# Reworked first-norm modulation path (row sums plus column matmuls) and a retimed schedule for attention, bias and modulation rows

A Trainium2 kernel in Tile, reviewed for correctness before it was run.

## The reference

~~~python
import math
import jax, jax.numpy as jnp
from jax import lax
import numpy as np
D_MODEL = 1024
BATCH = 1
SEQ = 256
DEPTH = 1
HEAD_DIM = 64
SB_HEADS = 8
MB_HEADS = 8
SB_WIDTH = SB_HEADS * HEAD_DIM
MB_WIDTH = MB_HEADS * HEAD_DIM
SB_QBLOCK = 128
MB_BLOCK = 256
MB_TOPK = 3
MB_QCHUNK = 64
REL_BUCKETS = 32
REL_MAX_DIST = 128
IN_WIDTH = 3 * SB_WIDTH + 3 * MB_WIDTH + 2 * D_MODEL
N_EXPERTS = 64
N_GROUPS = 8
TOPK_GROUPS = 4
TOPK_EXPERTS = 8
EXPERT_FF = 256
SHARED_FF = 256
ROUTED_SCALE = 2.5
MOE_ROW_BLOCK = 256
N_MOD = 6
EPS = 1e-6
NEG = -1e30
kernel_name = "hybrid_stickbreak_moba_moe_adaln"
def rms_norm(x, g):
    x32 = x.astype(jnp.float32)
    y = x32 * lax.rsqrt(jnp.mean(x32 * x32, axis=-1, keepdims=True) + EPS)
    return (y * g.astype(jnp.float32)).astype(x.dtype)
def modulate(h, shift, scale):
    return h * (1.0 + scale[:, None, :]) + shift[:, None, :]
def split_heads(t, n_heads):
    b, s, _ = t.shape
    return t.reshape(b, s, n_heads, HEAD_DIM).transpose(0, 2, 1, 3)
def merge_heads(t):
    b, h, s, d = t.shape
    return t.transpose(0, 2, 1, 3).reshape(b, s, h * d)
def t5_bucket(dist):
    n = jnp.maximum(dist, 0)
    max_exact = REL_BUCKETS // 2
    nf = jnp.maximum(n, 1).astype(jnp.float32)
    large = max_exact + (jnp.log(nf / max_exact) / math.log(REL_MAX_DIST / max_exact)
                         * (REL_BUCKETS - max_exact)).astype(jnp.int32)
    large = jnp.minimum(large, REL_BUCKETS - 1)
    return jnp.where(n < max_exact, n, large)
def stick_breaking_attention(q, k, v):
    s_len = q.shape[2]
    scale = HEAD_DIM ** -0.5
    outs = []
    for i in range(s_len // SB_QBLOCK):
        q0 = i * SB_QBLOCK
        kend = q0 + SB_QBLOCK
        qb = q[:, :, q0:kend]
        kb = k[:, :, :kend]
        vb = v[:, :, :kend]
        z = jnp.einsum('bhqd,bhkd->bhqk', qb, kb).astype(jnp.float32) * scale
        qpos = q0 + jnp.arange(SB_QBLOCK)
        kpos = jnp.arange(kend)
        past = kpos[None, :] < qpos[:, None]
        log_beta = jax.nn.log_sigmoid(z)
        log_rest = jnp.where(past, jax.nn.log_sigmoid(-z), 0.0)
        log_skip = lax.cumsum(log_rest, axis=3, reverse=True) - log_rest
        a = jnp.where(past, jnp.exp(log_beta + log_skip), 0.0)
        outs.append(jnp.einsum('bhqk,bhkd->bhqd', a.astype(v.dtype), vb))
    return jnp.concatenate(outs, axis=2)
def moba_attention(q, k, v, rel_bias):
    b, h, s_len, dh = q.shape
    nb = -(-s_len // MB_BLOCK)
    sp = nb * MB_BLOCK
    pad = ((0, 0), (0, 0), (0, sp - s_len), (0, 0))
    kp = jnp.pad(k, pad)
    vp = jnp.pad(v, pad)
    kblk = kp.reshape(b, h, nb, MB_BLOCK, dh)
    vblk = vp.reshape(b, h, nb, MB_BLOCK, dh)
    kbar = jnp.mean(kblk.astype(jnp.float32), axis=3)
    topk = min(MB_TOPK, nb)
    scale = dh ** -0.5
    bi = jnp.arange(b)[:, None, None, None]
    hi = jnp.arange(h)[None, :, None, None]
    hi5 = hi[..., None]
    offs = jnp.arange(MB_BLOCK)
    def chunk(ci):
        q0 = ci * MB_QCHUNK
        qc = lax.dynamic_slice_in_dim(q, q0, MB_QCHUNK, axis=2)
        qpos = q0 + jnp.arange(MB_QCHUNK)
        blk = q0 // MB_BLOCK
        gate = jnp.einsum('bhqd,bhnd->bhqn', qc.astype(jnp.float32), kbar)
        gate = jnp.where(jnp.arange(nb) < blk, gate, NEG)
        _, sel = lax.top_k(gate, topk)
        valid = sel < blk
        ksel = kblk[bi, hi, sel]
        vsel = vblk[bi, hi, sel]
        kpos_sel = sel[..., None] * MB_BLOCK + offs
        bias_sel = rel_bias[hi5, t5_bucket(qpos[:, None, None] - kpos_sel)]
        s_sel = jnp.einsum('bhqd,bhqjnd->bhqjn', qc, ksel).astype(jnp.float32) * scale + bias_sel
        s_sel = jnp.where(valid[..., None], s_sel, NEG).reshape(b, h, MB_QCHUNK, topk * MB_BLOCK)
        k_own = lax.dynamic_slice_in_dim(kp, blk * MB_BLOCK, MB_BLOCK, axis=2)
        v_own = lax.dynamic_slice_in_dim(vp, blk * MB_BLOCK, MB_BLOCK, axis=2)
        dist = qpos[:, None] - (blk * MB_BLOCK + offs)[None, :]
        s_own = jnp.einsum('bhqd,bhnd->bhqn', qc, k_own).astype(jnp.float32) * scale
        s_own = jnp.where(dist >= 0, s_own + rel_bias[:, t5_bucket(dist)], NEG)
        p = jax.nn.softmax(jnp.concatenate([s_sel, s_own], axis=-1), axis=-1)
        p_sel = p[..., :topk * MB_BLOCK].reshape(b, h, MB_QCHUNK, topk, MB_BLOCK)
        p_own = p[..., topk * MB_BLOCK:]
        return (jnp.einsum('bhqjn,bhqjnd->bhqd', p_sel.astype(v.dtype), vsel)
                + jnp.einsum('bhqn,bhnd->bhqd', p_own.astype(v.dtype), v_own))
    outs = lax.map(chunk, jnp.arange(s_len // MB_QCHUNK))
    return outs.transpose(1, 2, 0, 3, 4).reshape(b, h, s_len, dh)
def swiglu(x, w_gate, w_up, w_down):
    return (jax.nn.silu(x @ w_gate) * (x @ w_up)) @ w_down
def moe_ffn(xt, w_router, router_bias, w_gate_e, w_up_e, w_down_e, w_gate_sh, w_up_sh, w_down_sh):
    t = xt.shape[0]
    scores = jax.nn.sigmoid((xt @ w_router).astype(jnp.float32))
    choice = scores + router_bias.astype(jnp.float32)
    grp = choice.reshape(t, N_GROUPS, N_EXPERTS // N_GROUPS)
    grp_score = jnp.sum(lax.top_k(grp, 2)[0], axis=-1)
    _, gidx = lax.top_k(grp_score, TOPK_GROUPS)
    gmask = jnp.any(gidx[..., None] == jnp.arange(N_GROUPS), axis=1)
    emask = jnp.repeat(gmask, N_EXPERTS // N_GROUPS, axis=1)
    _, eidx = lax.top_k(jnp.where(emask, choice, NEG), TOPK_EXPERTS)
    wts = jnp.take_along_axis(scores, eidx, axis=1)
    wts = wts / jnp.sum(wts, axis=-1, keepdims=True) * ROUTED_SCALE
    n_assign = t * TOPK_EXPERTS
    e_flat = eidx.reshape(n_assign)
    tok_flat = jnp.repeat(jnp.arange(t, dtype=jnp.int32), TOPK_EXPERTS)
    w_flat = wts.reshape(n_assign)
    order = jnp.argsort(e_flat)
    e_s = e_flat[order]
    counts = jnp.bincount(e_flat, length=N_EXPERTS)
    start = jnp.cumsum(counts) - counts
    pcounts = (counts + MOE_ROW_BLOCK - 1) // MOE_ROW_BLOCK * MOE_ROW_BLOCK
    pend = jnp.cumsum(pcounts)
    pstart = pend - pcounts
    dest = pstart[e_s] + (jnp.arange(n_assign) - start[e_s])
    n_blk = -(-n_assign // MOE_ROW_BLOCK) + N_EXPERTS
    n_rows = n_blk * MOE_ROW_BLOCK
    tok_buf = jnp.zeros((n_rows,), jnp.int32).at[dest].set(tok_flat[order])
    w_buf = jnp.zeros((n_rows,), jnp.float32).at[dest].set(w_flat[order])
    blk_expert = jnp.minimum(
        jnp.searchsorted(pend, jnp.arange(n_blk) * MOE_ROW_BLOCK, side='right'), N_EXPERTS - 1)
    def body(acc, bidx):
        rows = lax.dynamic_slice_in_dim(tok_buf, bidx * MOE_ROW_BLOCK, MOE_ROW_BLOCK)
        wr = lax.dynamic_slice_in_dim(w_buf, bidx * MOE_ROW_BLOCK, MOE_ROW_BLOCK)
        e = blk_expert[bidx]
        ye = swiglu(xt[rows], w_gate_e[e], w_up_e[e], w_down_e[e]) * wr[:, None]
        return acc.at[rows].add(ye.astype(acc.dtype)), None
    routed, _ = lax.scan(body, jnp.zeros_like(xt), jnp.arange(n_blk))
    return routed + swiglu(xt, w_gate_sh, w_up_sh, w_down_sh)
def setup_inputs(seed: int = 0) -> dict:
    key = jax.random.key(seed)
    ks = jax.random.split(key, 24)
    f32 = jnp.float32
    L, D, E = DEPTH, D_MODEL, N_EXPERTS
    def nrm(k, shape, s):
        return jax.random.normal(k, shape, f32) * s
    return {
        "x": nrm(ks[0], (BATCH, SEQ, D), 1.0),
        "c": nrm(ks[1], (BATCH, D), 1.0),
        "norm1_g": 1.0 + nrm(ks[2], (L, D), 0.05),
        "norm2_g": 1.0 + nrm(ks[3], (L, D), 0.05),
        "w_ada": nrm(ks[4], (L, D, N_MOD * D), 0.5 * D ** -0.5),
        "b_ada": nrm(ks[5], (L, N_MOD * D), 0.02),
        "w_in": nrm(ks[6], (L, D, IN_WIDTH), D ** -0.5),
        "w_branch_sb": nrm(ks[7], (L, SB_WIDTH, D), SB_WIDTH ** -0.5),
        "w_branch_mb": nrm(ks[8], (L, MB_WIDTH, D), MB_WIDTH ** -0.5),
        "w_out": nrm(ks[9], (L, D, D), D ** -0.5),
        "w_router": nrm(ks[10], (L, D, E), D ** -0.5),
        "router_bias": nrm(ks[11], (L, E), 0.01),
        "w_gate_e": nrm(ks[12], (L, E, D, EXPERT_FF), D ** -0.5),
        "w_up_e": nrm(ks[13], (L, E, D, EXPERT_FF), D ** -0.5),
        "w_down_e": nrm(ks[14], (L, E, EXPERT_FF, D), EXPERT_FF ** -0.5),
        "w_gate_sh": nrm(ks[15], (L, D, SHARED_FF), D ** -0.5),
        "w_up_sh": nrm(ks[16], (L, D, SHARED_FF), D ** -0.5),
        "w_down_sh": nrm(ks[17], (L, SHARED_FF, D), SHARED_FF ** -0.5),
        "rel_bias": nrm(ks[18], (MB_HEADS, REL_BUCKETS), 0.5),
        "final_g": 1.0 + nrm(ks[19], (D,), 0.05),
    }
def reference(x, c, norm1_g, norm2_g, w_ada, b_ada, w_in, w_branch_sb, w_branch_mb, w_out,
              w_router, router_bias, w_gate_e, w_up_e, w_down_e, w_gate_sh, w_up_sh, w_down_sh,
              rel_bias, final_g):
    b, s, d = x.shape
    cuts = [SB_WIDTH, 2 * SB_WIDTH, 3 * SB_WIDTH,
            3 * SB_WIDTH + MB_WIDTH, 3 * SB_WIDTH + 2 * MB_WIDTH, 3 * SB_WIDTH + 3 * MB_WIDTH,
            3 * SB_WIDTH + 3 * MB_WIDTH + D_MODEL]
    for l in range(DEPTH):
        mod = jax.nn.silu(c) @ w_ada[l] + b_ada[l]
        shift1, scale1, gate1, shift2, scale2, gate2 = jnp.split(mod, N_MOD, axis=-1)
        h = modulate(rms_norm(x, norm1_g[l]), shift1, scale1)
        proj = h @ w_in[l]
        q_sb, k_sb, v_sb, q_mb, k_mb, v_mb, g_sb, g_mb = jnp.split(proj, cuts, axis=-1)
        o_sb = stick_breaking_attention(split_heads(q_sb, SB_HEADS), split_heads(k_sb, SB_HEADS),
                                        split_heads(v_sb, SB_HEADS))
        o_mb = moba_attention(split_heads(q_mb, MB_HEADS), split_heads(k_mb, MB_HEADS),
                              split_heads(v_mb, MB_HEADS), rel_bias)
        merged = (jax.nn.sigmoid(g_sb) * (merge_heads(o_sb) @ w_branch_sb[l])
                  + jax.nn.sigmoid(g_mb) * (merge_heads(o_mb) @ w_branch_mb[l]))
        x = x + gate1[:, None, :] * (merged @ w_out[l])
        h2 = modulate(rms_norm(x, norm2_g[l]), shift2, scale2)
        y = moe_ffn(h2.reshape(b * s, d), w_router[l], router_bias[l], w_gate_e[l], w_up_e[l],
                    w_down_e[l], w_gate_sh[l], w_up_sh[l], w_down_sh[l]).reshape(b, s, d)
        x = x + gate2[:, None, :] * y
    return rms_norm(x, final_g)
_drawn_inputs = setup_inputs
def setup_inputs(seed=0):
    import zlib
    import numpy as np
    out = dict(_drawn_inputs(seed))
    spreads = {}
    factors = {'norm1_g': 3.45}
    for name, (base, spread) in spreads.items():
        noise = np.random.default_rng([zlib.crc32(name.encode()), seed]).standard_normal(out[name].shape)
        drawn = base * np.exp(spread * noise) if base else spread * noise
        out[name] = __import__('jax').numpy.asarray(drawn.astype(out[name].dtype))
    for name, factor in factors.items():
        out[name] = (out[name] * factor).astype(out[name].dtype)
    return out
~~~

## The kernel before

This version passed the check below.

Parts that the change does not touch are left out, as marked.

~~~python
import math
from contextlib import ExitStack
import numpy as np
import concourse.bass as bass
import concourse.tile as tile
from concourse import mybir
from concourse._compat import with_exitstack
F32 = mybir.dt.float32
F32R = mybir.dt.float32r
BF = mybir.dt.bfloat16
I32 = mybir.dt.int32
U32 = mybir.dt.uint32
AF = mybir.ActivationFunctionType
OP = mybir.AluOpType
AX = mybir.AxisListType
PSUM = bass.MemoryType.PSUM
DRAM = bass.MemoryType.DRAM
D = 1024
NT = 2
NH = 8
DH = 64
NE = 64
FF = 256
EPS = 1e-6
NEG = -1e30
BUCKETS = 32
MAX_DIST = 128
RING = 7
LOOK = 7
SB_AT = ((8, 11, 13), (10, 12, 17), (14, 16, 21), (18, 20, 23))
MB_AT = ((22, 25, 27), (24, 27, 29), (28, 30, 33), (30, 33, 35))
BIAS_AT = (19, 19, 23, 25)
ROW_AT = tuple((3 + 4 * i, 3 + 4 * i, 3 + 4 * i, 5 + 4 * i) for i in range(8))
QK_AFTER = {0: (1, 1), 1: (2, 2), 3: (1, 1), 4: (2, 2)}
VALUES_AT = 10
SH_AT = 8
NFIX = 6
N128 = 4
N64 = 26
TILES = [(64, i) for i in range(0, NFIX, 2)]
_s = [(128, NFIX + i) for i in range(N128)]
_p = [(64, NFIX + N128 + i) for i in range(0, N64, 2)]
_q = [(32, NFIX + N128 + N64 + i) for i in range(0, NE - NFIX - N128 - N64, 4)]
_last = [_q.pop()]
while _s or _q:
    if _q:
        TILES.append(_q.pop(0))
    if _s:
        TILES.append(_s.pop(0))
TILES += _p + _last
CAP = [0] * NE
# ... lines 52 to 55 left out
C_ID, C_IOTA, C_PIO, C_KEY, C_END = 0, 128, 257, 264, 460
M_TRI, M_ONE, M_MASK, M_UST, M_END = 0, 128, 256, 640, 768
def shape_constants():
# ... lines 59 to 61 left out
    a[:, C_IOTA:C_IOTA + 129] = np.arange(129)
    for i, m in enumerate((32, 64, 128)):
        a[:, C_PIO + i] = p % m + 1
    e = np.arange(NE)
# ... lines 66 to 90 left out
def block_kernel(ctx: ExitStack, tc: tile.TileContext, x, c, norm1_g, norm2_g, w_ada, b_ada, w_in,
# ... lines 92 to 94 left out
    P = 128
    mm = nc.tensor.matmul
    EN = mybir.EngineType
    consts = ctx.enter_context(tc.tile_pool(name="consts", bufs=1))
    dram = ctx.enter_context(tc.tile_pool(name="dram", bufs=1, space=DRAM))
    wk = ctx.enter_context(tc.tile_pool(name="wk", bufs=1))
    ring = ["w8"] * RING
    SIZES = {"w8": RING, "whi": 2, "wlo": 2}
    def k8(tag, shape, dtype=F32):
        return wk.tile(shape, dtype, name=tag, tag=tag, bufs=SIZES.get(tag, 1))
    def w8():
        ring.append(ring.pop(0))
        return k8(ring[-1], [P, 2048])
    def join(*tags):
        ring[:0] = tags
    def small(parts=P, width=512, dtype=F32):
        return wk.tile([parts, width], dtype, name="mg", tag="mg", bufs=4)
    cT = consts.tile([P, 8], F32, name="cT")
    nc.scalar.dma_start(cT, c[0].rearrange("(p j) -> p j", j=8))
    ca = consts.tile([P, C_END], F32, name="ca")
    xs = k8("xs", [P, NT, D])
    wr = consts.tile([P, 8, NE], F32, name="wr")
    biasr = consts.tile([P, NE], F32, name="biasr")
    ident = ca[:, C_ID:C_ID + P]
    iota, iota1 = ca[:, C_IOTA:C_IOTA + P], ca[:, C_IOTA + 1:C_IOTA + 1 + P]
    slot_no = {m: ca[:, C_PIO + i:C_PIO + i + 1] for i, m in enumerate((32, 64, 128))}
    identb = consts.tile([P, P], BF, name="identb")
    ustb = consts.tile([P, P], BF, name="ustb")
    onesb = consts.tile([P, P], BF, name="onesb")
    epst = consts.tile([P, 1], F32, name="epst")
    nc.gpsimd.memset(epst, EPS)
    sr = k8("sr", [P, 2, D])
    g2r = k8("g2r", [P, 2, D])
    G2, shift2 = g2r[:, 0], g2r[:, 1]
    gate2 = consts.tile([P, D], F32, name="gate2")
    ss2 = consts.tile([P, 10], F32, name="ss2")
    def load_gu(wg, wu, h):
        w = w8().rearrange("p (g j f) -> p g j f", g=2, j=4)
        nc.sync.dma_start(w[:, 0], wg.rearrange("(p j) f -> p j f", j=8)[:, 4 * h:4 * h + 4])
        nc.sync.dma_start(w[:, 1], wu.rearrange("(p j) f -> p j f", j=8)[:, 4 * h:4 * h + 4])
        return [w[:, :, j, :] for j in range(4)]
    def load_dn(wd):
        w = w8().rearrange("p (j n) -> p j n", j=2)
        nc.sync.dma_start(w, wd.rearrange("(p j) n -> p j n", j=2))
        return w
    h2, h2v, hp3, r1 = [], [], [], []
    pc = ctx.enter_context(ExitStack())
    pc.enter_context(tc.manual_schedule(engines={EN.PE, EN.Activation, EN.DVE}))
    with ExitStack() as pa:
        ps = pa.enter_context(tc.tile_pool(name="ps", bufs=2, reuse_waits="tile", space=PSUM))
        def big():
            return ps.tile([P, 512], F32, name="big", tag="big", bufs=4)
        def att():
            return ps.tile([P, 512], F32, name="att", tag="att", bufs=4)
        views = {"ada": w_ada[0].rearrange("(p j) n -> p j n", j=8),
                 "in": w_in[0].rearrange("(j p) n -> p j n", p=P),
                 "sb": w_branch_sb[0].rearrange("(j p) n -> p j n", p=P),
                 "mb": w_branch_mb[0].rearrange("(j p) n -> p j n", p=P),
                 "out": w_out[0].rearrange("(j p) n -> p j n", p=P)}
        loaded, pair = {}, [None]
        def load(key):
            if key[0] == "x":
                nc.sync.dma_start(xs, x[0].rearrange("(t p) d -> p t d", p=P))
                return
            if key[0] == "ca":
                nc.sync.dma_start(ca, const_a)
                return
            if key[0] == "g2":
                nc.sync.dma_start(G2, norm2_g[0:1].to_broadcast([P, D]))
                return
            if key[0] == "cm":
                nc.sync.dma_start(cm, const_m)
                return
            if key[0] == "adaj":
                w = loaded[key] = w8().rearrange("p (g j n) -> p g j n", g=2, j=8)
                for g, n in enumerate((1, 0)):
                    o = D * n + 128 * key[1]
                    nc.sync.dma_start(w[:, g], views["ada"][:, :, o:o + 128])
                return
            if key[0] == "inj":
                if key[1] % 2 == 0:
                    pair[0] = w8().rearrange("p (j n) -> p j n", j=2)
                w = loaded[key] = pair[0][:, key[1] % 2]
                nc.sync.dma_start(w, views["in"][:, key[1], 0:1024])
                return
            name, n, h = key
            w = loaded[key] = w8()
            nc.sync.dma_start(w.rearrange("p (j n) -> p j n", j=4),
                              views[name][:, h:h + 4, 512 * n:512 * n + 512])
        split = {}
        def split4(key):
            w, hi, lo = loaded.pop(key), k8("whi", [P, 2048], F32R), k8("wlo", [P, 2048], F32R)
            nc.scalar.activation(hi, w, AF.Copy)
            nc.vector.tensor_tensor(lo, w, hi.bitcast(F32), op=OP.subtract)
            split[key] = [(hi[:, 512 * j:512 * j + 512], lo[:, 512 * j:512 * j + 512]) for j in range(4)]
        def split_late(key):
            tags = [["qksb1", "qksb2", "qksb3", "ada"], ["qkmb0", "qkmb1", "qkmb2", "qkmb3"]]
            hi, lo = ([wk.tile([P, 512], F32R, name="late", tag=t, bufs=2 if t == "ada" else 1) for t in a] for a in tags)
            w = loaded.pop(key)
            for j in range(4):
                wj = w[:, 512 * j:512 * j + 512]
                nc.scalar.activation(hi[j], wj, AF.Copy)
                nc.vector.tensor_tensor(lo[j], wj, hi[j].bitcast(F32), op=OP.subtract)
            split[key] = list(zip(hi, lo))
        def mm3(p, aa, ww, start, stop):
            n = len(aa)
            for i in range(n):
                mm(p, aa[i][0], ww[i][0], start=start and i == 0, stop=False)
                mm(p, aa[i][1], ww[i][0], start=False, stop=False)
            for i in range(n):
                mm(p, aa[i][0], ww[i][1], start=False, stop=stop and i == n - 1)
        gate1 = sr[:, 1]
        cm = k8("cm", [P, M_END])
        ones = cm[:, M_ONE:M_ONE + P]
        sbmask = cm[:, M_MASK:M_MASK + 384]
        gb = consts.tile([P, 24], F32, name="gb")
        biasq = consts.tile([P, 8, 2], F32, name="biasq")
        modq = consts.tile([P, 8, 3], F32, name="modq")
        trir = k8("or", [P, 2, P], F32R)
        onesr = trir[:, 1]
        cpad = consts.tile([P, 8, 32], F32, name="cpad")
        nc.gpsimd.memset(cpad, 0.0)
        rows24 = wk.tile([24, P], F32, name="rows24", tag="zs", bufs=4)
        hh = k8("hh", [P, 8, 256], F32R)
        hl = k8("hl", [P, 8, 256], F32R)
        qkv, oT = {}, {}
        vv = k8("vv", [P, 2, NT, 512])
        for i, name in enumerate(("sb", "mb")):
            qk = [k8(f"qk{name}{hp}", [P, 2, 256]) for hp in range(4)]
            qkv[name] = ([a[:, 0] for a in qk], [a[:, 1] for a in qk], vv[:, i])
            oT[name] = {}
        graw = {}
        acc = {}
        def begin():
            nc.scalar.preload_act_table_set("silu_and_others")
            nc.gpsimd.dma_start(rows24[0:8], norm1_g[0].rearrange("(j p) -> j p", p=P))
            nc.gpsimd.dma_start(rows24[8:24], b_ada[0, 0:2 * D].rearrange("(j p) -> j p", p=P))
            nc.scalar.activation(cpad[:, :, 0], cT, AF.Silu)
            nc.scalar.preload_act_table_set("sqrt_and_others")
        def late_consts():
            nc.gpsimd.tensor_copy(identb, ident)
            nc.gpsimd.tensor_copy(ustb, cm[:, M_UST:M_UST + P])
            nc.gpsimd.tensor_copy(onesb, ones)
            nc.vector.memset(wr[:, 0, 0:1], 0.0)
            nc.vector.memset(biasr[:, 0:1], 0.0)
            nc.gpsimd.dma_start(wr, w_router[0].rearrange("(j p) e -> p j e", j=8))
            nc.gpsimd.dma_start(biasr, router_bias[0:1].to_broadcast([P, NE]))
            nc.scalar.activation(trir, cm[:, M_TRI:M_TRI + 2 * P].rearrange("p (i q) -> p i q", i=2), AF.Copy)
        xn, scr = ([a[:, t] for t in range(NT)] for a in (k8("gr0", [P, NT, D]), k8("gr1", [P, NT, D])))
        def norm1():
            ss = consts.tile([P, 6], F32, name="ss")
            nc.scalar.activation(scr[0], xs[:, 0], AF.Square, accum_out=ss[:, 0:1])
            nc.vector.scalar_tensor_tensor(scr[1], xs[:, 1], 1.0, xs[:, 1], op0=OP.mult, op1=OP.mult,
                                           accum_out=ss[:, 1:2])
            nc.scalar.activation(ss[:, 2:4], ss[:, 0:2], AF.Sqrt, scale=1.0 / D, bias=epst)
            nc.scalar.preload_act_table_set("natural_log_exp_and_others")
            nc.vector.reciprocal(ss[:, 4:6], ss[:, 2:4])
            for t in range(NT):
                nc.vector.tensor_scalar(xn[t], xs[:, t], ss[:, 4 + t:5 + t], None, op0=OP.mult)
        def columns():
            p = att()
            nc.tensor.transpose(p[:, 0:24], rows24, ident[0:24, 0:24])
            nc.vector.tensor_copy(gb, p[:, 0:24])
            nc.vector.tensor_scalar(biasq[:, :, 0], gb[:, 16:24], 1.0, None, op0=OP.add)
            nc.vector.tensor_copy(biasq[:, :, 1], gb[:, 8:16])
        xT, ada_p = {}, {}
        def ada(j):
            p = att()
            w = loaded.pop(("adaj", j))
            for g in range(2):
                for k in range(8):
                    i = 32 * (k % 4)
                    mm(p[i:i + 32, 128 * g:128 * g + 128], cpad[:, k, :], w[:, g, k, :], start=k < 4, stop=k >= 4,
                       skip_group_check=True)
            sb = ada_p[j] = wk.tile([P, 256], F32, name="adasb", tag="ada", bufs=2)
            nc.scalar.activation(sb, p[:, 0:256], AF.Copy)
        def turned(j):
            p = xT[j] = att()
            for t in range(NT):
                nc.tensor.transpose(p[:, t * 128:t * 128 + 128], xn[t][:, j * 128:(j + 1) * 128], ident)
        def modulated(j):
            sb, pt = ada_p.pop(j), att()
            for g in range(2):
                nc.tensor.transpose(pt[:, g * 128:(g + 1) * 128], sb[:, g * 128:(g + 1) * 128], ident)
            m = modq[:, j]
            nc.vector.tensor_reduce(m[:, 0:2], pt[:, 0:256].rearrange("p (g q r) -> p g q r", q=4, r=32)[:, :, :, 0],
                                    axis=AX.X, op=OP.add)
            nc.vector.tensor_tensor(m[:, 0:2], m[:, 0:2], biasq[:, j], op=OP.add)
            nc.vector.tensor_tensor(m[:, 2:3], m[:, 0:1], gb[:, j:j + 1], op=OP.mult)
            src = xT.pop(j)[:, 0:256]
            nc.scalar.activation(hh[:, j, :], src, AF.Identity, scale=m[:, 2:3], bias=m[:, 1:2])
            hf = wk.tile([P, 256], F32, name="hf", tag="zs", bufs=4)
            nc.vector.tensor_scalar(hf, src, m[:, 2:3], m[:, 1:2], op0=OP.mult, op1=OP.add)
            nc.vector.tensor_tensor(hl[:, j, :], hf, hh[:, j, :].bitcast(F32), op=OP.subtract)
        def row_hi(j):
            w = loaded[("inj", j)]
            if j % 2 == 0:
                split["hl"] = k8("whi", [P, 2, 2, 512], F32R), k8("wlo", [P, 2, 2, 512], F32R)
            hi, lo = (a[:, j % 2] for a in split["hl"])
            for n in range(2):
                nc.scalar.activation(hi[:, n], w[:, 512 * n:512 * n + 512], AF.Copy)
                split["inj", n, j] = [(hi[:, n], lo[:, n])]
        def row_lo(j):
            w = loaded.pop(("inj", j))
            for n in range(2):
                h, l = split["inj", n, j][0]
                nc.vector.tensor_tensor(l, w[:, 512 * n:512 * n + 512], h.bitcast(F32), op=OP.subtract)
        def first_row(a, b):
            for n in range(2):
                for t in range(NT):
                    if a + b == 0:
                        acc[n, t] = big()
                    mm(acc[n, t], (hh, hl)[a][:, 0, t * 128:(t + 1) * 128], split["inj", n, 0][0][b], start=a + b == 0,
                       stop=False)
        def proj_row(j, n, t):
            ts = slice(t * 128, (t + 1) * 128)
            mm3(acc[n, t], [(hh[:, j, ts], hl[:, j, ts])], split["inj", n, j], False, j == 7)
        rows = {}
        def row_bias(i):
            d = (gate1, shift2, gate2, gate2)[i]
            nc.vector.memset(d[:, 0:1], 0.0)
            nc.gpsimd.dma_start(d, b_ada[0:1, D * (i + 2):D * (i + 3)].to_broadcast([P, D]))
        def row_sums(n, part):
            if part == 0:
                rows[n] = att()
            w = loaded.pop(("ada", n, 4 * part)).rearrange("p (j n) -> p j n", j=4)
            for j in range(4):
                i = 32 * j
                mm(rows[n][i:i + 32, :], cpad[:, 4 * part + j, :], w[:, j, :], start=part == 0, stop=part == 1,
                   skip_group_check=True)
        def row_split(n):
            r = rows[n]
            hi = wk.tile([P, 512], F32R, name="adahi", tag="ada", bufs=2)
            nc.scalar.activation(hi, r, AF.Copy)
            lo = wk.tile([P, 512], F32R, name="adalo", tag="ada", bufs=2)
            nc.vector.tensor_tensor(lo, r, hi.bitcast(F32), op=OP.subtract)
            rows[n] = (hi, lo)
        def row_spread(n):
            p = att()
            hi, lo = rows.pop(n)
            mm(p, onesr, hi, start=True, stop=False)
            mm(p, onesr, lo, start=False, stop=True)
            hs = slice(512 * (n % 2), 512 * (n % 2) + 512)
            d = (gate1, shift2, gate2, gate2)[(n - 4) // 2][:, hs]
            nc.vector.tensor_tensor(d, p, d, op=OP.add)
            if n in (8, 9):
                nc.vector.scalar_tensor_tensor(G2[:, hs], d, 1.0, G2[:, hs], op0=OP.add, op1=OP.mult)
        def proj(n, h, t):
            if h == 0:
                acc[n, t] = big()
            ts = slice(t * 128, (t + 1) * 128)
            mm3(acc[n, t], [(hh[:, h + j, ts], hl[:, h + j, ts]) for j in range(4)], split["in", n, h], h == 0, h == 4)
        qt = {}
        def backwards(a):
            ap = [list(d) for d in a.ap]
            step, n = ap[-1]
            ap[-1] = [-step, n]
            return bass.AP(tensor=a.tensor, offset=a.offset + step * (n - 1), ap=ap)
        def proj_out(n, t):
            p = acc.pop((n, t))
            if n in (0, 1, 3, 4):
                qt[n, t] = small()
# ... lines 357 to 375 left out
        def bias_consts():
# ... lines 377 to 379 left out
            relT = hk["rel"] = consts.tile([BUCKETS + 1, NH], F32, name="relT")
            nc.gpsimd.memset(relT, 1.0)
            nc.gpsimd.dma_start(relT[:BUCKETS, :], rel_bias.rearrange("h b -> b h"))
        def bias_values():
            p = att()
            mm(p[0:NH, 0:384], hk.pop("rel"), hk.pop("cb"), start=True, stop=True)
            bv = small(NH, 384)
            nc.vector.tensor_copy(bv, p[0:NH, 0:384])
            bvd = dram.tile([NH, 384], F32, name="bvd")
            nc.gpsimd.dma_start(bvd, bv)
            hk["d"] = bvd
        hk = {}
        def bias_load(hp):
            hk[hp] = small().rearrange("p (h c) -> p h c", h=2)
            nc.gpsimd.dma_start(hk[hp], bass.AP(tensor=hk["d"].tensor, offset=hk["d"].offset + 768 * hp,
                                                ap=[[1, P], [384, 2], [1, 256]]))
        st = {}
        def sb1(hp):
            q, k, v = qkv["sb"]
            zz = []
            for r in (0, 64):
                z = att()
                mm(z[:, 0:256], k[hp][r:r + 64, 0:128], q[hp][r:r + 64, :], start=True, stop=True)
                mm(z[:, 256:384], k[hp][r:r + 64, 128:256], q[hp][r:r + 64, 128:256], start=True, stop=True)
                zz.append(z)
            s, e = [], []
            for i in range(2):
                s.append(wk.tile([P, 384], F32, name="zs", tag="zs", bufs=4))
                nc.vector.tensor_tensor(s[i], zz[i][:, 0:384], sbmask, op=OP.add)
            for i in range(2):
                e.append(wk.tile([P, 384], F32, name="e", tag="e", bufs=3))
                nc.scalar.activation(e[i], s[i], AF.Abs)
                nc.scalar.activation(e[i], e[i], AF.Exp, scale=-1.0)
                nc.scalar.activation(e[i], e[i], AF.Ln, bias=1.0)
                nc.vector.scalar_tensor_tensor(e[i], s[i], 0.0, e[i], op0=OP.max, op1=OP.add)
            er = k8(f"gr{hp % 2}", [P, 4, 512], F32R)[:, :, 0:384]
            for i in range(2):
                nc.scalar.activation(er[:, 2 * i], e[i], AF.Copy)
                nc.vector.tensor_tensor(er[:, 2 * i + 1], e[i], er[:, 2 * i].bitcast(F32), op=OP.subtract)
            st["sb", hp] = (s, e, er)
        def sb2(hp):
            s, e, er = st["sb", hp]
            for i in range(2):
                p = att()
                for k in range(2):
                    mm(p[:, 0:384], trir[:, 0], er[:, 2 * i + k], start=k == 0, stop=False, skip_group_check=True)
                mm(p[:, 128:256], ones, e[i][:, 256:384], start=False, stop=True, skip_group_check=True)
                nc.vector.tensor_tensor(s[i], s[i], p[:, 0:384], op=OP.subtract)
                nc.scalar.activation(s[i], s[i], AF.Exp)
        def heads_out(name, hp):
            aa, v = st.pop((name, hp))[0], qkv[name][2]
            po = att()
            for i in range(2):
                h, r = 2 * hp + i, 64 * i
                mm(po[r:r + 64, 0:256], v[:, 0, h * 64:h * 64 + 64], aa[i][:, 0:256], start=True,
                   stop=False, skip_group_check=True)
            for i in range(2):
                h, r = 2 * hp + i, 64 * i
                mm(po[r:r + 64, 128:256], v[:, 1, h * 64:h * 64 + 64], aa[i][:, 256:384], start=False,
                   stop=True, skip_group_check=True)
            o = k8(f"qk{name}{hp}", [P, 2, 256], F32R)
            oT[name][hp] = (o[:, 0], o[:, 1])
            nc.scalar.activation(o[:, 0], po[:, 0:256], AF.Copy)
            nc.vector.tensor_tensor(o[:, 1], po[:, 0:256], o[:, 0].bitcast(F32), op=OP.subtract)
        def mb1(hp):
            q, k, v = qkv["mb"]
            bias = hk.pop(hp)
            zz = []
            for r in (0, 64):
                z = att()
                mm(z[:, 0:128], q[hp][r:r + 64, 0:128], k[hp][r:r + 64, 0:128], start=True, stop=True)
                mm(z[:, 128:384], q[hp][r:r + 64, 128:256], k[hp][r:r + 64, :], start=True, stop=True)
                zz.append(z)
            ss, pp = [], []
            mx = wk.tile([P, 12], F32, name="mx", bufs=2)
            for i in range(2):
                s = wk.tile([P, 384], F32, name="s", tag="zs", bufs=4)
                nc.vector.tensor_tensor(s[:, 0:128], zz[i][:, 0:128], bias[:, i, 128:256], op=OP.add)
                nc.vector.tensor_tensor(s[:, 128:384], zz[i][:, 128:384], bias[:, i, :], op=OP.add)
                nc.vector.tensor_reduce(mx[:, 2 * i:2 * i + 1], s[:, 0:128], axis=AX.X, op=OP.max, negate=True)
                nc.vector.tensor_reduce(mx[:, 2 * i + 1:2 * i + 2], s[:, 128:384], axis=AX.X, op=OP.max, negate=True)
                ss.append(s)
            for i in range(2):
                pr = wk.tile([P, 384], F32, name="e", tag="e", bufs=3)
                s = ss[i]
                nc.scalar.activation(pr[:, 0:128], s[:, 0:128], AF.Exp, bias=mx[:, 2 * i:2 * i + 1],
                                     accum_out=mx[:, 4 + 2 * i:5 + 2 * i])
                nc.scalar.activation(pr[:, 128:384], s[:, 128:384], AF.Exp, bias=mx[:, 2 * i + 1:2 * i + 2],
                                     accum_out=mx[:, 5 + 2 * i:6 + 2 * i])
                pp.append(pr)
            nc.vector.reciprocal(mx[:, 8:12], mx[:, 4:8])
            for i in range(2):
                nc.vector.tensor_scalar(pp[i][:, 0:128], pp[i][:, 0:128], mx[:, 8 + 2 * i:9 + 2 * i], None,
                                        op0=OP.mult)
                nc.vector.tensor_scalar(pp[i][:, 128:384], pp[i][:, 128:384], mx[:, 9 + 2 * i:10 + 2 * i], None,
                                        op0=OP.mult)
            st["mb", hp] = (ss, pp)
        def mb2(hp):
            ss, pp = st["mb", hp]
            for i in range(2):
                pt = att()
                for b in range(3):
                    nc.tensor.transpose(pt[:, b * 128:(b + 1) * 128], pp[i][:, b * 128:(b + 1) * 128], ident)
                nc.scalar.activation(ss[i].rearrange("p (b q) -> p b q", b=3),
                                     backwards(pt[:, 0:384].rearrange("p (b q) -> p b q", b=3)), AF.Copy)
        def sigmoids(g):
            for t in range(NT):
                nc.scalar.activation(graw[g, t], graw[g, t], AF.Sigmoid)
            if g:
                nc.scalar.preload_act_table_set("sqrt_and_others")
        mT = {}
        mg = {}
        def branch(g, half, t):
            name = ("sb", "mb")[g]
            p = big()
            ts = slice(t * 128, (t + 1) * 128)
            mm3(p, [(oT[name][j][0][:, ts], oT[name][j][1][:, ts]) for j in range(4)], split[name, half, 0], True, True)
            m = small()
            nc.vector.tensor_tensor(m, p, graw[g, t][:, half * 512:half * 512 + 512], op=OP.mult)
            if g:
                nc.vector.tensor_tensor(mg[half, t], mg[half, t], m, op=OP.add)
            else:
                mg[half, t] = m
        def merged(half, t):
# ... lines 504 to 530 left out
        def squares(half, t):
            hs = slice(half * 512, half * 512 + 512)
            sq = small()
            nc.scalar.activation(sq, xs[:, t, hs], AF.Square, accum_out=ss2[:, 2 * half + t:2 * half + t + 1])
            e = nc.vector if half else nc.gpsimd
            e.tensor_tensor(h2[t][:, hs], xs[:, t, hs], G2[:, hs], op=OP.mult)
        def norm2(t):
            nc.scalar.activation(ss2[:, 6 + t:7 + t], ss2[:, 2 + t:3 + t], AF.Sqrt, scale=1.0 / D,
                                 bias=ss2[:, 4 + t:5 + t])
            nc.vector.reciprocal(ss2[:, 8 + t:9 + t], ss2[:, 6 + t:7 + t])
            for hs in (slice(0, 512), slice(512, D)):
                nc.vector.scalar_tensor_tensor(h2[t][:, hs], h2[t][:, hs], ss2[:, 8 + t:9 + t], shift2[:, hs],
                                               op0=OP.mult, op1=OP.add)
        def part(t, k):
            src = h2v[t] if k == 0 else r1[t]
            nc.scalar.activation(hp3[t][k], src, AF.Copy)
            n = 4 if t and k == 0 else 8
            nc.gpsimd.tensor_tensor((hp3[t][2] if k else r1[t])[:, 0:n], src[:, 0:n], hp3[t][k][:, 0:n], op=OP.subtract)
        def second_half(t):
            nc.vector.tensor_tensor(r1[t][:, 4:8], h2v[t][:, 4:8], hp3[t][0][:, 4:8], op=OP.subtract)
        def channel_tiles():
            h = k8("gr0", [P, NT, D])
            h2.extend(h[:, t] for t in range(NT))
            h2v.extend(h[:, t].rearrange("q (p j) -> q j p", j=8) for t in range(NT))
            hp3.extend(([k8("qksb0", [P, 8, P], BF)], []))
            r1.extend(a.rearrange("p (j q) -> p j q", j=8) for a in (sr[:, 0], sr[:, 1]))
        plan = []
        def do(f, *args, keys=()):
            plan.append((keys, lambda: f(*args)))
        do(begin)
        do(norm1, keys=[("x",)])
        do(ada, 0, keys=[("adaj", 0), ("ca",)])
        do(turned, 0)
        do(columns)
        do(row_hi, 0, keys=[("inj", 0)])
        do(modulated, 0)
        do(row_lo, 0)
        do(turned, 1)
        do(first_row, 0, 0)
        do(row_hi, 1, keys=[("inj", 1)])
        do(row_lo, 1)
        do(ada, 1, keys=[("adaj", 1)])
        do(first_row, 1, 0)
        do(modulated, 1)
        do(first_row, 0, 1)
        for j in range(1, 7):
            do(ada, j + 1, keys=[("adaj", j + 1)])
            do(proj_row, j, 0, 0)
            do(turned, j + 1)
            do(modulated, j + 1)
            do(row_hi, j + 1, keys=[("inj", j + 1)])
            do(row_lo, j + 1)
            do(proj_row, j, 0, 1)
            do(proj_row, j, 1, 0)
            do(proj_row, j, 1, 1)
        do(late_consts, keys=[("cm",)])
        do(bias_consts)
        at_tick = {}
        def at(tick, f, *args, keys=()):
            at_tick.setdefault(tick, []).append((keys, lambda: f(*args)))
        units = [(0, 7, 0), (0, 7, 1), (1, 7, 0), (1, 7, 1)]
        units += [(n, h, t) for n in range(2, 10) for h in (0, 4) for t in range(NT)]
        for i, (n, h, t) in enumerate(units):
            if h and n in (0, 1, 3, 4):
                at(i + QK_AFTER[n][t], transposed, n, t)
        for p in range(4):
            for name, ticks, one, two in (("sb", SB_AT[p], sb1, sb2), ("mb", MB_AT[p], mb1, mb2)):
                at(ticks[0], one, p)
                at(ticks[1], two, p)
                at(ticks[2], heads_out, name, p)
        at(3, lambda: load(("g2",)))
        for i in range(4):
            at(2 + 8 * i, row_bias, i)
        at(VALUES_AT, bias_values)
        for i in range(4):
            at(BIAS_AT[i], bias_load, i)
        for i, ticks in enumerate(ROW_AT):
            n = 4 + i
            at(ticks[0], row_sums, n, 0, keys=[("ada", n, 0)])
            at(ticks[1], row_sums, n, 1, keys=[("ada", n, 4)])
            at(ticks[2], row_split, n)
            at(ticks[3], row_spread, n)
        for i, (n, h, t) in enumerate(units):
            if t == 0 and i > 0:
                nxt = units[i + 2] if i + 2 < len(units) else None
                key = ("in", nxt[0], nxt[1]) if nxt else ("sb", 0, 0)
                do(split4, key, keys=[key])
            if h == 7:
                do(proj_row, 7, n, t)
            else:
                do(proj, n, h, t)
            if h:
                do(proj_out, n, t)
            plan.extend(at_tick.pop(i, ()))
        for i in sorted(at_tick):
            plan.extend(at_tick[i])
        do(join, "vv")
        bunits = [(g, half, t) for half in range(2) for g in range(2) for t in range(NT)]
        for i, (g, half, t) in enumerate(bunits):
            if t == 0:
                nxt = bunits[i + 2] if i + 2 < len(bunits) else None
                key = (("sb", "mb")[nxt[0]], nxt[1], 0) if nxt else ("out", 0, 0)
                do(split4, key, keys=[key])
            if i == 0:
                do(sigmoids, 0)
# ... lines 636 to 668 left out
    ps = ctx.enter_context(tc.tile_pool(name="ps2", bufs=1, reuse_waits="tile", space=PSUM))
    HALVES = ((0, 512), (512, 512))
    CUTS = ((0, 512), (512, 256), (768, 256))
    accs = [[ps.tile([P, 512], F32, name=f"acc{t}{h}") for h in range(2)] for t in range(NT)]
    def rot():
        return ps.tile([P, 512], F32, name="rot", tag="rot", bufs=3)
    def gub():
        return ps.tile([P, 512], F32, name="gu", tag="gu", bufs=1)
    def sm(name, shape, dtype=F32, bufs=1):
        return wk.tile(shape, dtype, name=name, tag=name, bufs=bufs)
# ... lines 679 to 687 left out
    fold = wk.tile([P, NE], F32, name="fold", tag="zs", bufs=4)
# ... lines 689 to 710 left out
    def copy_logits(t):
        lg = wk.tile([P, 128], F32, name="lg", tag="ada", bufs=2)
# ... lines 713 to 718 left out
    def choose(t):
        tmp = wk.tile([P, 384], F32, name="tmp", tag="e", bufs=3)
# ... lines 721 to 748 left out
    def rank():
        p = pps.pop("p")
        kr = wk.tile([NE, NE], F32, name="kr", tag="zs", bufs=4)
# ... lines 752 to 765 left out
    def past_capacity():
# ... lines 767 to 770 left out
        key = wk.tile([NE, 2, NE], F32, name="key", tag="ada", bufs=2)
# ... lines 772 to 783 left out
        late = wk.tile([P, NE, 4], F32, name="late", tag="ada", bufs=2)
# ... lines 785 to 790 left out
        ranks = wk.tile([1, NE], I32, name="ranks", tag="zs", bufs=4)
# ... lines 792 to 818 left out
    late_d = dram.tile([P, NE, 4], F32, name="late_d")
    ranks_d = dram.tile([1, NE], I32, name="ranks_d")
    order_d = dram.tile([1, NE], I32, name="order_d")
    def late_expert(k):
# ... lines 823 to 832 left out
        for first in (0, 128):
# ... lines 834 to 836 left out
            S = wk.tile([P, NT, 128], BF, name="S", tag="zs", bufs=4)
# ... lines 838 to 844 left out
            ST = wk.tile([P, 256], F32R, name="ST", tag="e", bufs=3)
# ... lines 846 to 872 left out
    def swiglu(p):
        sg = wk.tile([P, FF], F32, name="sg", tag="zs", bufs=4)
# ... lines 875 to 882 left out
    def hidden_T(sg):
# ... lines 884 to 886 left out
        at = wk.tile([P, 2, P], F32, name="at", tag="zs", bufs=4)
# ... lines 888 to 907 left out
    def slots(i):
# ... lines 909 to 911 left out
        S = wk.tile([P, NT, n, cap], BF, name="S", tag="zs", bufs=4)
# ... lines 913 to 977 left out
    def slot_map(i):
# ... lines 979 to 986 left out
        ST = wk.tile([P, 256], F32R, name="ST", tag="e", bufs=3)
        nc.vector.tensor_scalar(ST, pq[:, 0:256], slot_no[cap], None, op0=OP.is_equal)
        wsl = sm("wsl", [P, 1], bufs=2)
        scr = wk.tile([P, 256], F32, name="scr", tag="zs", bufs=4)
        nc.vector.scalar_tensor_tensor(scr, ST.bitcast(F32), 1.0, pq[:, 256:512], op0=OP.mult, op1=OP.mult,
                                       accum_out=wsl)
        return ST, wsl
    def down_cut(py, at, wd, cap, c, steps):
        o, n = c
        for jj, s in steps:
# ... lines 997 to 999 left out
    def weighted(py, wsl, c):
        o, n = c
        y = wk.tile([P, 512], F32, name="y", tag="ada", bufs=2)[:, 0:n]
        nc.vector.scalar_tensor_tensor(y, py[:, 0:n], wsl, gate2[:, o:o + n], op0=OP.mult, op1=OP.mult)
        return y
    def split_y(y):
# ... lines 1006 to 1009 left out
        return yh, yl
    def down(at, wd, cap, wsl):
        ys = []
        for c in HALVES:
# ... lines 1014 to 1017 left out
    def sums(t, c):
        o, n = c
        return accs[t][o // 512][:, o % 512:o % 512 + n]
    def scatter_cut(ST, y, c, stop=False):
        for k, part in enumerate(y):
            for t in range(NT):
# ... lines 1024 to 1026 left out
    def scatter(ST, ys):
        for c, y in zip(HALVES, ys):
            scatter_cut(ST, y, c)
    def last_down(at, wd, cap, wsl, ST):
        ys = []
        for i, c in enumerate(CUTS):
# ... lines 1033 to 1062 left out
    S = slots(0)
# ... lines 1064 to 1072 left out
    def final_gain(w):
        one = wk.tile([1, P], F32, name="one", tag="zs", bufs=4)
# ... lines 1075 to 1098 left out
    for i in range(len(TILES)):
# ... lines 1100 to 1108 left out
        else:
# ... lines 1110 to 1112 left out
            S = slots(i + 1)
# ... lines 1114 to 1135 left out
_INS = ['x', 'c', 'norm1_g', 'norm2_g', 'w_ada', 'b_ada', 'w_in', 'w_branch_sb', 'w_branch_mb', 'w_out',
        'w_router', 'router_bias', 'w_gate_e', 'w_up_e', 'w_down_e', 'w_gate_sh', 'w_up_sh', 'w_down_sh',
        'rel_bias', 'final_g']
def kernel(**inputs):
# ... lines 1140 to 1146 left out
    for n, a in host.items():
        arrays[f"in_{n}_dram"] = a
        args.append(nc.dram_tensor(f"in_{n}_dram", a.shape, mybir.dt.from_np(a.dtype), kind="ExternalInput").ap())
    args.append(nc.dram_tensor("out_0_dram", (1, 256, D), F32, kind="ExternalOutput").ap())
# ... lines 1151 to 1155 left out
~~~

## The change

The shift and scale of the first norm are now computed like the other modulation rows. Weights come in contiguous 512-column pieces through `row_sums`, and `shift_scale` then folds the four partial rows into per-channel columns with a matmul against a column of ones. Two token transposes share one PSUM bank, and the second half of the modulation is delayed until it is needed. The stick-breaking and softmax steps are each split by an extra stage (`sb_parts`, `mb_norm`) so that ScalarE and VectorE wait less on each other, and the tick tables are adjusted to match.

~~~diff
--- before.py
+++ after.py
@@ -26,14 +26,14 @@
 BUCKETS = 32
 MAX_DIST = 128
 RING = 7
 LOOK = 7
-SB_AT = ((8, 11, 13), (10, 12, 17), (14, 16, 21), (18, 20, 23))
-MB_AT = ((22, 25, 27), (24, 27, 29), (28, 30, 33), (30, 33, 35))
+SB_AT = ((8, 9, 11, 13), (10, 11, 13, 17), (14, 15, 17, 21), (18, 19, 21, 23))
+MB_AT = ((22, 23, 25, 27), (24, 25, 27, 29), (28, 29, 31, 33), (30, 31, 33, 35))
 BIAS_AT = (19, 19, 23, 25)
 ROW_AT = tuple((3 + 4 * i, 3 + 4 * i, 3 + 4 * i, 5 + 4 * i) for i in range(8))
 QK_AFTER = {0: (1, 1), 1: (2, 2), 3: (1, 1), 4: (2, 2)}
-VALUES_AT = 10
+VALUES_AT = 9
 SH_AT = 8
 NFIX = 6
 N128 = 4
 N64 = 26
@@ -120,8 +120,10 @@
     slot_no = {m: ca[:, C_PIO + i:C_PIO + i + 1] for i, m in enumerate((32, 64, 128))}
     identb = consts.tile([P, P], BF, name="identb")
     ustb = consts.tile([P, P], BF, name="ustb")
     onesb = consts.tile([P, P], BF, name="onesb")
+    onec = consts.tile([P, 1], F32, name="onec")
+    nc.gpsimd.memset(onec, 1.0)
     epst = consts.tile([P, 1], F32, name="epst")
     nc.gpsimd.memset(epst, EPS)
     sr = k8("sr", [P, 2, D])
     g2r = k8("g2r", [P, 2, D])
@@ -163,14 +165,8 @@
                 nc.sync.dma_start(G2, norm2_g[0:1].to_broadcast([P, D]))
                 return
             if key[0] == "cm":
                 nc.sync.dma_start(cm, const_m)
-                return
-            if key[0] == "adaj":
-                w = loaded[key] = w8().rearrange("p (g j n) -> p g j n", g=2, j=8)
-                for g, n in enumerate((1, 0)):
-                    o = D * n + 128 * key[1]
-                    nc.sync.dma_start(w[:, g], views["ada"][:, :, o:o + 128])
                 return
             if key[0] == "inj":
                 if key[1] % 2 == 0:
                     pair[0] = w8().rearrange("p (j n) -> p j n", j=2)
@@ -222,9 +218,9 @@
         for i, name in enumerate(("sb", "mb")):
             qk = [k8(f"qk{name}{hp}", [P, 2, 256]) for hp in range(4)]
             qkv[name] = ([a[:, 0] for a in qk], [a[:, 1] for a in qk], vv[:, i])
             oT[name] = {}
-        graw = {}
+        graw, rows = {}, {}
         acc = {}
         def begin():
             nc.scalar.preload_act_table_set("silu_and_others")
             nc.gpsimd.dma_start(rows24[0:8], norm1_g[0].rearrange("(j p) -> j p", p=P))
@@ -256,33 +252,33 @@
             nc.tensor.transpose(p[:, 0:24], rows24, ident[0:24, 0:24])
             nc.vector.tensor_copy(gb, p[:, 0:24])
             nc.vector.tensor_scalar(biasq[:, :, 0], gb[:, 16:24], 1.0, None, op0=OP.add)
             nc.vector.tensor_copy(biasq[:, :, 1], gb[:, 8:16])
-        xT, ada_p = {}, {}
-        def ada(j):
+        xT = {}
+        def turned(j):
             p = att()
-            w = loaded.pop(("adaj", j))
-            for g in range(2):
-                for k in range(8):
-                    i = 32 * (k % 4)
-                    mm(p[i:i + 32, 128 * g:128 * g + 128], cpad[:, k, :], w[:, g, k, :], start=k < 4, stop=k >= 4,
+            for i in range(2):
+                xT[j + i] = p[:, 256 * i:256 * i + 256]
+                for t in range(NT):
+                    nc.tensor.transpose(xT[j + i][:, t * 128:t * 128 + 128], xn[t][:, (j + i) * 128:(j + i + 1) * 128],
+                                        ident)
+        def summed(n):
+            sb = wk.tile([P, 512], F32, name="adasb", tag="ada", bufs=2)
+            nc.scalar.activation(sb, rows[n], AF.Copy)
+            rows[n] = sb
+        def shift_scale(u):
+            p = big() if u == 0 else att()
+            for i in range(2):
+                sb = rows.pop(2 * i + u)
+                for k in range(4):
+                    mm(p[:, 4 * i + k:4 * i + k + 1], sb[:, 128 * k:128 * k + 128], onec, start=True, stop=True,
                        skip_group_check=True)
-            sb = ada_p[j] = wk.tile([P, 256], F32, name="adasb", tag="ada", bufs=2)
-            nc.scalar.activation(sb, p[:, 0:256], AF.Copy)
-        def turned(j):
-            p = xT[j] = att()
-            for t in range(NT):
-                nc.tensor.transpose(p[:, t * 128:t * 128 + 128], xn[t][:, j * 128:(j + 1) * 128], ident)
+            m, js = modq[:, 4 * u:4 * u + 4], slice(4 * u, 4 * u + 4)
+            nc.vector.tensor_tensor(m[:, :, 1], p[:, 0:4], biasq[:, js, 1], op=OP.add)
+            nc.vector.tensor_tensor(m[:, :, 0], p[:, 4:8], biasq[:, js, 0], op=OP.add)
+            nc.vector.tensor_tensor(m[:, :, 2], m[:, :, 0], gb[:, js], op=OP.mult)
         def modulated(j):
-            sb, pt = ada_p.pop(j), att()
-            for g in range(2):
-                nc.tensor.transpose(pt[:, g * 128:(g + 1) * 128], sb[:, g * 128:(g + 1) * 128], ident)
-            m = modq[:, j]
-            nc.vector.tensor_reduce(m[:, 0:2], pt[:, 0:256].rearrange("p (g q r) -> p g q r", q=4, r=32)[:, :, :, 0],
-                                    axis=AX.X, op=OP.add)
-            nc.vector.tensor_tensor(m[:, 0:2], m[:, 0:2], biasq[:, j], op=OP.add)
-            nc.vector.tensor_tensor(m[:, 2:3], m[:, 0:1], gb[:, j:j + 1], op=OP.mult)
-            src = xT.pop(j)[:, 0:256]
+            m, src = modq[:, j], xT.pop(j)
             nc.scalar.activation(hh[:, j, :], src, AF.Identity, scale=m[:, 2:3], bias=m[:, 1:2])
             hf = wk.tile([P, 256], F32, name="hf", tag="zs", bufs=4)
             nc.vector.tensor_scalar(hf, src, m[:, 2:3], m[:, 1:2], op0=OP.mult, op1=OP.add)
             nc.vector.tensor_tensor(hl[:, j, :], hf, hh[:, j, :].bitcast(F32), op=OP.subtract)
@@ -298,30 +294,24 @@
             w = loaded.pop(("inj", j))
             for n in range(2):
                 h, l = split["inj", n, j][0]
                 nc.vector.tensor_tensor(l, w[:, 512 * n:512 * n + 512], h.bitcast(F32), op=OP.subtract)
-        def first_row(a, b):
-            for n in range(2):
-                for t in range(NT):
-                    if a + b == 0:
-                        acc[n, t] = big()
-                    mm(acc[n, t], (hh, hl)[a][:, 0, t * 128:(t + 1) * 128], split["inj", n, 0][0][b], start=a + b == 0,
-                       stop=False)
         def proj_row(j, n, t):
             ts = slice(t * 128, (t + 1) * 128)
-            mm3(acc[n, t], [(hh[:, j, ts], hl[:, j, ts])], split["inj", n, j], False, j == 7)
-        rows = {}
+            if j == 0:
+                acc[n, t] = big()
+            mm3(acc[n, t], [(hh[:, j, ts], hl[:, j, ts])], split["inj", n, j], j == 0, j == 7)
         def row_bias(i):
             d = (gate1, shift2, gate2, gate2)[i]
             nc.vector.memset(d[:, 0:1], 0.0)
             nc.gpsimd.dma_start(d, b_ada[0:1, D * (i + 2):D * (i + 3)].to_broadcast([P, D]))
-        def row_sums(n, part):
-            if part == 0:
+        def row_sums(n, h):
+            if h == 0:
                 rows[n] = att()
-            w = loaded.pop(("ada", n, 4 * part)).rearrange("p (j n) -> p j n", j=4)
+            w = loaded.pop(("ada", n, h)).rearrange("p (j n) -> p j n", j=4)
             for j in range(4):
                 i = 32 * j
-                mm(rows[n][i:i + 32, :], cpad[:, 4 * part + j, :], w[:, j, :], start=part == 0, stop=part == 1,
+                mm(rows[n][i:i + 32, :], cpad[:, h + j, :], w[:, j, :], start=h == 0, stop=h == 4,
                    skip_group_check=True)
         def row_split(n):
             r = rows[n]
             hi = wk.tile([P, 512], F32R, name="adahi", tag="ada", bufs=2)
@@ -410,8 +400,12 @@
                 e.append(wk.tile([P, 384], F32, name="e", tag="e", bufs=3))
                 nc.scalar.activation(e[i], s[i], AF.Abs)
                 nc.scalar.activation(e[i], e[i], AF.Exp, scale=-1.0)
                 nc.scalar.activation(e[i], e[i], AF.Ln, bias=1.0)
+            st["sb", hp] = (s, e)
+        def sb_parts(hp):
+            s, e = st["sb", hp]
+            for i in range(2):
                 nc.vector.scalar_tensor_tensor(e[i], s[i], 0.0, e[i], op0=OP.max, op1=OP.add)
             er = k8(f"gr{hp % 2}", [P, 4, 512], F32R)[:, :, 0:384]
             for i in range(2):
                 nc.scalar.activation(er[:, 2 * i], e[i], AF.Copy)
@@ -466,8 +460,11 @@
                                      accum_out=mx[:, 4 + 2 * i:5 + 2 * i])
                 nc.scalar.activation(pr[:, 128:384], s[:, 128:384], AF.Exp, bias=mx[:, 2 * i + 1:2 * i + 2],
                                      accum_out=mx[:, 5 + 2 * i:6 + 2 * i])
                 pp.append(pr)
+            st["mb", hp] = (ss, pp, mx)
+        def mb_norm(hp):
+            ss, pp, mx = st["mb", hp]
             nc.vector.reciprocal(mx[:, 8:12], mx[:, 4:8])
             for i in range(2):
                 nc.vector.tensor_scalar(pp[i][:, 0:128], pp[i][:, 0:128], mx[:, 8 + 2 * i:9 + 2 * i], None,
                                         op0=OP.mult)
@@ -557,33 +554,44 @@
         plan = []
         def do(f, *args, keys=()):
             plan.append((keys, lambda: f(*args)))
         do(begin)
+        do(row_sums, 0, 0, keys=[("ada", 0, 0)])
         do(norm1, keys=[("x",)])
-        do(ada, 0, keys=[("adaj", 0), ("ca",)])
+        do(row_sums, 0, 4, keys=[("ada", 0, 4)])
+        do(columns, keys=[("ca",)])
+        do(summed, 0)
         do(turned, 0)
-        do(columns)
+        do(row_sums, 2, 0, keys=[("ada", 2, 0)])
+        do(row_sums, 2, 4, keys=[("ada", 2, 4)])
+        do(summed, 2)
         do(row_hi, 0, keys=[("inj", 0)])
+        do(shift_scale, 0)
         do(modulated, 0)
         do(row_lo, 0)
-        do(turned, 1)
-        do(first_row, 0, 0)
-        do(row_hi, 1, keys=[("inj", 1)])
-        do(row_lo, 1)
-        do(ada, 1, keys=[("adaj", 1)])
-        do(first_row, 1, 0)
-        do(modulated, 1)
-        do(first_row, 0, 1)
-        for j in range(1, 7):
-            do(ada, j + 1, keys=[("adaj", j + 1)])
+        do(turned, 2)
+        for j in range(7):
+            if j == 4:
+                do(row_sums, 3, 4, keys=[("ada", 3, 4)])
+                do(summed, 3)
+                do(shift_scale, 1)
+                do(modulated, 4)
             do(proj_row, j, 0, 0)
-            do(turned, j + 1)
-            do(modulated, j + 1)
+            if j + 1 != 4:
+                do(modulated, j + 1)
             do(row_hi, j + 1, keys=[("inj", j + 1)])
             do(row_lo, j + 1)
             do(proj_row, j, 0, 1)
             do(proj_row, j, 1, 0)
             do(proj_row, j, 1, 1)
+            if j < 3:
+                n, h = ((1, 0), (1, 4), (3, 0))[j]
+                do(row_sums, n, h, keys=[("ada", n, h)])
+                if j == 1:
+                    do(summed, 1)
+                    do(turned, 4)
+            if j == 4:
+                do(turned, 6)
         do(late_consts, keys=[("cm",)])
         do(bias_consts)
         at_tick = {}
         def at(tick, f, *args, keys=()):
@@ -593,22 +601,22 @@
         for i, (n, h, t) in enumerate(units):
             if h and n in (0, 1, 3, 4):
                 at(i + QK_AFTER[n][t], transposed, n, t)
         for p in range(4):
-            for name, ticks, one, two in (("sb", SB_AT[p], sb1, sb2), ("mb", MB_AT[p], mb1, mb2)):
-                at(ticks[0], one, p)
-                at(ticks[1], two, p)
-                at(ticks[2], heads_out, name, p)
+            for name, ticks, *steps in (("sb", SB_AT[p], sb1, sb_parts, sb2), ("mb", MB_AT[p], mb1, mb_norm, mb2)):
+                for tick, f in zip(ticks, steps):
+                    at(tick, f, p)
+                at(ticks[3], heads_out, name, p)
         at(3, lambda: load(("g2",)))
         for i in range(4):
-            at(2 + 8 * i, row_bias, i)
+            at(8 * i, row_bias, i)
         at(VALUES_AT, bias_values)
         for i in range(4):
             at(BIAS_AT[i], bias_load, i)
         for i, ticks in enumerate(ROW_AT):
             n = 4 + i
             at(ticks[0], row_sums, n, 0, keys=[("ada", n, 0)])
-            at(ticks[1], row_sums, n, 1, keys=[("ada", n, 4)])
+            at(ticks[1], row_sums, n, 4, keys=[("ada", n, 4)])
             at(ticks[2], row_split, n)
             at(ticks[3], row_spread, n)
         for i, (n, h, t) in enumerate(units):
             if t == 0 and i > 0:
~~~

## The check

The check is the build for the chip, then a run in the instruction-level simulator with its race detector on. The run must end, and the outputs must be finite and agree with the reference within bounds. The ways it can end:

A. it passes
B. a data race: two accesses to the same memory (SBUF, PSUM or DRAM) that nothing orders, a PSUM bank conflict among them
C. a semaphore race: a wait that different increments can meet, or an increment or clear that is not ordered with a wait and can change what the wait sees
D. deadlock or hang: instructions wait on each other for ever, whether the build finds the cycle, the simulator stops, or the run times out
E. NaN or inf turns up in an output or on the way
F. wrong values: finite, but they differ from the reference by more than the check allows
G. a read of memory that was never written or still holds another tile's data, or an access out of bounds
H. the build refuses the kernel: no space, an operand or instruction that the hardware rules do not allow, or a check of the builder such as low-precision accumulation
I. the chip stops the program with an error

## The review, before the run

**New modulation arithmetic.** `row_sums(n, h)` loads `views["ada"][:, h:h+4, 512n:512n+512]` and multiplies by `cpad[:, h + j, :]`. The row order `(p j)` matches `cT`. Each `j` owns its own quadrant, with `start=h == 0` and `stop=h == 4`, so the groups do not clear one another. The unused 31 rows of each strip are zero because `cpad` is memset.

`shift_scale(u)` pops rows `u` (shift) and `2 + u` (scale). Output column `4*i + k` is channel block `4u + k`. `biasq[:, js, 1]` is shift and `biasq[:, js, 0]` is scale plus one, as before. Each one-column matmul is complete by itself, so a later `start=True` in the bank costs nothing. Safe.

**PSUM slots.**
- `big`: `shift_scale(0)` takes one and VectorE frees it before the fourth accumulator is needed.
- `att`: at j == 4, `xT[4..5]`, `rows[3]` and the `shift_scale(1)` tile take at most three of four.

**SBUF slots.**
- "ada" (2): rows 0 and 2 are freed by `shift_scale(0)`. Rows 1 and 3 are freed at j == 4, before `row_split(4)` at tick 3.
- "w8" (7): pieces are consumed in load order. The shared `inj` pair is released by `row_lo` of its odd member. No cycle.
- "e" (3): `sb1(1)` at tick 10 wants a fourth tile and waits for `sb2(0)` at 11, whose inputs come from `sb_parts(0)` at 9. `mb1(3)` at 30 waits for `mb2(2)` at 31. In these ticks, and likewise at 25, for which `mb1(1)` at 24 waits, the lower `p` is planned first, so `sb2(0)` precedes `sb_parts(1)`, `mb2(0)` precedes `mb_norm(1)` and `mb2(2)` precedes `mb_norm(3)`. No cycle.
- "zs", "mx", "gr0" and "gr1" are released before reuse. The `st` tuples agree with their readers.
- `onec` adds only one small constant.

**`bias_values` at tick 9.** No `qt` tile is live there, and the first `bias_load` is at 19. Safe.

**`row_bias` retimed from `2 + 8 * i` to `8 * i`.** This deserves the least trust. `row_bias` puts the bias row into the destination, and `row_spread` adds the product onto it. The destinations are `(gate1, shift2, gate2, gate2)`, so `gate2` is used twice. It first holds scale2 for n = 8, 9, then the real gate for n = 10, 11.

`ROW_AT` is unchanged, so `row_spread(n)` runs at `5 + 4*(n - 4)`: n=8 at 21, n=9 at 25, n=10 at 29, n=11 at 33. `row_bias(3)` was at 26, just after n=9. It is now at 24, between n=8 and n=9. There are 36 units, so both ticks lie inside the unit loop and the plan order really is 24 before 25.

At tick 24, `nc.gpsimd.dma_start(d, b_ada[0:1, D * (i + 2):D * (i + 3)]...)` overwrites all of `gate2` with the gate bias. At 25, `row_spread(9)` executes `nc.vector.tensor_tensor(d, p, d, op=OP.add)` on columns 512 to 1023.
- Those columns of `G2` get scale2 with gate2's bias instead of its own, an error of about 0.03.
- The sum stays in `gate2`, so `row_spread(11)` at 33 adds on top. The second half of the gate becomes scale2 product + gate2 product + gate bias.

The scale2 product has size about 0.5 × 0.6 = 0.3, as large as the gate itself. The expert output is of order one, so half of the final columns are off by roughly ten percent or more, and the perturbed `G2` also moves router logits.

Tile orders conflicting accesses in traced order. The memset and DMA follow n=8's reads, and n=9 waits for the DMA. So there is no race, no stale tile and no deadlock; the values are simply finite and wrong. The other three destinations keep their order: 0 before 5, 8 before 13, 16 before 21.

Chances: A 4, B 1, C 1, D 4, E 1, F 86, G 1, H 2, I 0.

Forecast: F

## The result

The version gave wrong values.

~~~text
output 0 (1, 256, 1024): relative error 1.581e-01 (under 2e-2 is asked for); farthest at (0, 149, 809): 0.879764199256897 for -1.7289361953735352
~~~

## The repair

A later version passed the same check. Against the failing version:

~~~diff
--- before.py
+++ after.py
@@ -602,19 +602,19 @@
             if h and n in (0, 1, 3, 4):
                 at(i + QK_AFTER[n][t], transposed, n, t)
         for p in range(4):
             for name, ticks, *steps in (("sb", SB_AT[p], sb1, sb_parts, sb2), ("mb", MB_AT[p], mb1, mb_norm, mb2)):
                 for tick, f in zip(ticks, steps):
                     at(tick, f, p)
                 at(ticks[3], heads_out, name, p)
         at(3, lambda: load(("g2",)))
         for i in range(4):
-            at(8 * i, row_bias, i)
+            at((0, 8, 16, 26)[i], row_bias, i)
         at(VALUES_AT, bias_values)
         for i in range(4):
             at(BIAS_AT[i], bias_load, i)
         for i, ticks in enumerate(ROW_AT):
             n = 4 + i
             at(ticks[0], row_sums, n, 0, keys=[("ada", n, 0)])
             at(ticks[1], row_sums, n, 4, keys=[("ada", n, 4)])
             at(ticks[2], row_split, n)
             at(ticks[3], row_spread, n)
~~~

## Why

**The fault.** The line is `at(8 * i, row_bias, i)`. For `i` equal to 3 it plans `row_bias(3)` at tick 24; the earlier version, `at(2 + 8 * i, row_bias, i)`, planned it at tick 26.

`row_bias(i)` loads a bias row over the whole of its destination. `row_spread(n)` later adds the product onto one half of it with `nc.vector.tensor_tensor(d, p, d, op=OP.add)`. The destinations are `(gate1, shift2, gate2, gate2)`. So `gate2` serves twice: for n = 8, 9 it holds scale2 until that has been multiplied into `G2`, and for n = 10, 11 it becomes the real gate.

`ROW_AT` gives `row_spread(n)` the tick 5 + 4(n − 4): 21, 25, 29 and 33 for n = 8, 9, 10 and 11. There are 4 + 32 = 36 units, and `plan.extend(at_tick.pop(i, ()))` places each tick's work after unit `i`, so tick order is code order.

The events on `gate2` are then:

1. Tick 16: `row_bias(2)` loads the scale2 bias over both halves.
2. Tick 21: `row_spread(8)` adds the product in columns 0 to 511 and updates that half of `G2`.
3. Tick 24: `row_bias(3)` loads the gate bias over both halves. The scale2 bias in columns 512 to 1023 has not been used yet and is lost.
4. Tick 25: `row_spread(9)` adds the scale2 product onto the gate bias and multiplies one plus the result into the second half of `G2`.
5. Tick 29: `row_spread(10)` adds the gate product in the first half, which is right.
6. Tick 33: `row_spread(11)` adds the gate product onto a second half that still holds the scale2 product.

The second half of `gate2` ends as gate bias + scale2 product + gate product. From the input scales, the extra term is about 0.5 × 0.6 = 0.3, as large as the gate product itself. The second half of `G2` has a much smaller error, the difference of two bias rows drawn with scale 0.02.

`weighted` multiplies expert outputs by `gate2[:, o:o + n]`, so the spoiled half reaches the output. A relative error of 1.581e-01 is of the size this predicts. The farthest element is in column 809, inside the spoiled half.

**The repair.** The only changed line is `at((0, 8, 16, 26)[i], row_bias, i)`. It keeps ticks 0, 8 and 16 and puts `row_bias(3)` back at 26, after `row_spread(9)` at 25 and before `row_spread(10)` at 29. Each bias again meets only its own products. This cures the order; it does not hide it from the check.

Ticks 0, 8 and 16 are unchanged by the repair and pass, so moving the first three loads was harmless. The new `row_sums`, `shift_scale` and `turned` path, `sb_parts`, `mb_norm`, `onec` and the tick tables all stay as they were in the failing version, and have no part in the fault.

**Not settled.** No run separates the share of the error that comes from `gate2` from the share through `G2`, nor shows whether any token chose different experts.

## On a chip

A chip would give the same kind of wrong result without any error, because the instructions themselves ask for the load before the last use of the old value, and synchronising them correctly only carries out that order. This rests on the code; no chip run is shown.

## The review in hindsight

The review found the fault and chose the right letter. The deciding step was to write both schedules out as numbers for the one destination listed twice: "`row_bias(3)` was at 26, just after n=9. It is now at 24, between n=8 and n=9." It also asked why nothing would stop the run, and saw that a correctly ordered overwrite is neither a race nor a stale read.

One statement leaves something out: "half of the final columns are off by roughly ten percent or more" says nothing of the other half, though the review goes on to mention router logits. The second half of `G2` scales the second half of `h2`, which feeds the router and expert matmuls that sum over all channels, and the final norm divides each row by its root mean square over all columns. The other half of the output is therefore disturbed too, though probably much less. This does not change the forecast.

## What to carry to other kernels

When a preload is moved earlier in a hand-written schedule, list every use of its destination under its old meaning and check that the last of them still comes first. A formula such as `8 * i` that is right for some indices can be wrong for the one whose buffer is shared, so work out each index separately. Synchronisation inferred from traced order does not protect against a value overwritten too soon; here it showed only as a comparison error.
